# A change to a kernel

A Trainium2 kernel in Tile. Each change is traced through the code before it is run; then its result is given, and at the end why.

## The inputs

From the reference program:

~~~python
D_MODEL = 1024
BATCH = 1
SEQ = 256
DEPTH = 2
N_MIXERS = 2
N_SELF_HEADS = 12
N_MEM_HEADS = 4
HEAD_DIM = 64
SELF_WIDTH = N_SELF_HEADS * HEAD_DIM
MEM_WIDTH = N_MEM_HEADS * HEAD_DIM
MIX_WIDTH = SELF_WIDTH + MEM_WIDTH
N_MEM = 256
D_FF = -(-8 * D_MODEL // (3 * 256)) * 256
FOX_Q_BLOCK = 128
MOBA_BLOCK = 256
MOBA_TOPK = 3
MOBA_Q_CHUNK = 32
N_FOX_LAYERS = (DEPTH + 1) // 2
N_MOBA_LAYERS = DEPTH // 2
FOX_PROJ = 3 * SELF_WIDTH + N_SELF_HEADS + MEM_WIDTH
MOBA_PROJ = 3 * SELF_WIDTH + MEM_WIDTH
NEG = -1e30
RMS_EPS = 1e-6
DEPTH_2 = 1
MLA_HEADS = 16
MLA_Q_RANK = 256
MLA_KV_RANK = 256
MLA_NOPE_DIM = 64
MLA_ROPE_DIM = 32
MLA_QK_DIM = MLA_NOPE_DIM + MLA_ROPE_DIM
MLA_V_DIM = D_MODEL // MLA_HEADS
ROPE_THETA = 10000.0
DIFF_HEADS = 8
DIFF_QK_DIM = 64
DIFF_V_DIM = D_MODEL // DIFF_HEADS
N_EXPERTS = 16
CAPACITY_FACTOR = 2
EXPERT_FF = 2 * D_MODEL
Q_BLOCK = 128
EPS = 1e-6
IN_WIDTH = sum(IN_COLS)
_drawn_inputs = setup_inputs
def setup_inputs(seed=0):
    out = dict(first_inputs(seed))
    for name, value in second_inputs(seed + 1).items():
        if name != "x":
            out[name + "_2"] = value
    return out
def setup_inputs(seed=0):
    import zlib
    import numpy as np
    out = dict(_drawn_inputs(seed))
    spreads = {}
    factors = {'norm_mem': 8.0,
     'attn_norm_w_2': 3.377,
     'b_gate_2': 8.0,
     'mla_q_norm_w_2': 8.0,
     'mla_kv_norm_w_2': 8.0,
     'mla_q_hnorm_w_2': 8.0,
     'mla_k_hnorm_w_2': 8.0,
     'diff_q_hnorm_w_2': 6.173,
     'diff_k_hnorm_w_2': 5.092,
     'diff_subln_w_2': 5.149,
     'ffn_norm_w_2': 4.511}
    for name, (base, spread) in spreads.items():
        noise = np.random.default_rng([zlib.crc32(name.encode()), seed]).standard_normal(out[name].shape)
        drawn = base * np.exp(spread * noise) if base else spread * noise
        out[name] = __import__('jax').numpy.asarray(drawn.astype(out[name].dtype))
    for name, factor in factors.items():
        out[name] = (out[name] * factor).astype(out[name].dtype)
    return out
~~~

## The kernel

This version passes the check below. Parts that the changes do not touch are left out, as marked.

~~~python
from collections import deque
from contextlib import ExitStack, contextmanager
import concourse.bass as bass
import concourse.tile as tile
from concourse import mybir
from concourse._compat import with_exitstack
F32 = mybir.dt.float32
F32R = mybir.dt.float32r
I32 = mybir.dt.int32
U32 = mybir.dt.uint32
AF = mybir.ActivationFunctionType
ALU = mybir.AluOpType
AX = mybir.AxisListType
PSUM = bass.MemoryType.PSUM
S = 256
D = 1024
# ... lines 17 to 23 left out
LOWEST = -3.0e38
# ... lines 25 to 30 left out
]
TWO_PI_PARTS = [6.28125, 0.00193023681640625, 5.066394805908203e-06, 3.968374517882012e-09]
# ... lines 33 to 39 stand in the diff
UNIT = 2048
PIECE = 1024
# ... lines 42 to 49 stand in the diff
        u += [("B", "v", layer, 0, 0), ("B", "v", layer, 0, 1)]
        u += [("A", "qk", layer, p) for p in range(4)]
        u += [("N", "v1", layer)]
        u += [("A", "qk", layer, p) for p in (4, 5)]
        u += [("A", "qm", layer)]
        if layer == 0:
            u += [("A", "mk", 0), ("N", "mv", 0)]
        u += [("B", "wo", layer, n, k) for k in range(2) for n in range(2)]
        if layer == 0:
            u += [("A", "mk", 1)]
        for kind, j in ffn_order():
            u += [(kind, kind, layer, j)]
# ... lines 62 to 76 stand in the diff
        seq.append(("G", j))
        if j >= 2 and j % 2 == 0 and j < 20:
            seq.append(("D", j // 2 - 1))
    seq.append(("D", 9))
    seq.append(("D", 10))
# ... lines 82 to 84 left out
def kernel_body(ctx: ExitStack, tc: tile.TileContext, a: dict, out: bass.AP):
    nc = tc.nc
    @contextmanager
    def ahead(n=1500):
        p0 = tc.cur_priority
        tc.cur_priority = max(0, p0 - n)
        p1 = tc.cur_priority
        yield
# ... lines 93 to 99 stand in the diff
        return pd.tile([128, 512], F32, tag="d", name="pd_t")
    def pat():
        return pa.tile([128, 512], F32, tag="a", name="pa_t")
    cst = const.tile([128, C_N], F32, name="cst")
    par = const.tile([128, P_N], F32, name="par")
    ident = cst[:, C_ID:C_ID + 128]
    mask = cst[:, C_MASK:C_MASK + 256]
    nhalf = const.tile([128, 4], F32, name="nhalf")
    ones = const.tile([128, 128], F32, name="ones")
    h = const.tile([128, 2, D], F32, name="h")
    rwh = const.tile([128, 128], F32R, name="rwh")
    rwl = const.tile([128, 128], F32R, name="rwl")
    right = ctx.enter_context(ExitStack())
    xs_p = right.enter_context(tc.tile_pool(name="xs", bufs=2, side="right"))
# ... lines 114 to 121 stand in the diff
        return par[:, P_G + 8 * i:P_G + 8 * i + 8]
    def load_g(i):
        g = xs_p.tile([128, D], F32, tag="xs", name="g")
        nc.gpsimd.dma_start(out=g, in_=a["gs"][i:i + 1, :].to_broadcast([128, D]))
        return g
    def square_sum(src, acc):
        n = src.shape[-1]
        j = jk_p.tile([128, 512], F32, tag="junk", name="junk")
        nc.scalar.activation(out=j[:, :n], in_=src, func=AF.Square, accum_out=acc)
    def rsqrt_mean(dst, src, n, keep=None):
        nc.gpsimd.tensor_scalar(dst, src, 1.0 / n, EPS, ALU.mult, ALU.add)
        neg_half_power(dst)
    def neg_half_power(dst):
        nh = nhalf[:, 0:1]
        for _ in dst.shape[2:]:
            nh = nh.unsqueeze(2)
        nc.gpsimd.tensor_tensor(dst, dst, nh.to_broadcast(list(dst.shape)), op=ALU.pow)
    n_dense = len(UNITS)
    n_exp = NE * 24
# ... lines 141 to 147 stand in the diff
        e, r = divmod(i - n_dense, 24)
        if r < 8:
            return a["eg"][e, r * 128:(r + 1) * 128, :]
        if r < 16:
            return a["eu"][e, (r - 8) * 128:(r - 7) * 128, :]
        c = r - 16
        return a["ed"][e, c * 256:(c + 1) * 256, :].rearrange("(c p) n -> p c n", p=128)
    def load_next():
        i = nxt[0]
        if i >= n_dense + n_exp:
# ... lines 158 to 178 stand in the diff
        w = 768 if u[1] == "uq" else PIECE
        pieces.append((i, 0, w))
        pieces.append((i, w, w))
# ... lines 182 to 184 left out
    def emit_split():
# ... lines 186 to 194 left out
        nc.vector.tensor_tensor(lo[:, :w], src, hi[:, :w].bitcast(F32), op=ALU.subtract)
# ... lines 196 to 199 left out
    def next_piece(kind):
        k = n_used[0]
        n_used[0] += 1
        while n_split[0] <= min(k + LOOK, len(pieces) - 1):
            emit_split()
# ... lines 205 to 214 stand in the diff
        nc.tensor.matmul(o, ll, rh, start=False, stop=stop, skip_group_check=True)
    def piece_a(kind, o, xh, xl):
        hi, lo = next_piece(kind)
        for k in range(8):
            mm3(o, hi[:, k * 128:(k + 1) * 128], lo[:, k * 128:(k + 1) * 128],
                xh[:, k, :], xl[:, k, :], k == 0, k == 7)
    def piece_b(kind, os, k0, nk, n, xh, xl, first, last):
        hi, lo = next_piece(kind)
        for t in range(2):
            for k in range(nk):
                mm3(os[t], xh[:, k0 + k, t * 128:(t + 1) * 128], xl[:, k0 + k, t * 128:(t + 1) * 128],
                    hi[:, k * n:(k + 1) * n], lo[:, k * n:(k + 1) * n],
                    first and k == 0, last and k == nk - 1)
    def unit_a(kind, xh, xl, ticks=1):
        ps = pdt()
        for c in range(2):
# ... lines 231 to 241 stand in the diff
    def unit_n(kind, xh, xl, ticks=1):
        ps = pdt()
        os = [ps[:, 0:256], ps[:, 256:512]]
        hl = [next_piece(kind), next_piece(kind)]
        for t in range(2):
            for k in range(8):
                hi, lo = hl[k // 4]
                o = (k % 4) * 256
                mm3(os[t], xh[:, k, t * 128:(t + 1) * 128], xl[:, k, t * 128:(t + 1) * 128],
                    hi[:, o:o + 256], lo[:, o:o + 256], k == 0, k == 7)
            tick(ticks)
# ... lines 253 to 257 left out
    def feed_split(banks, g, xh, xl, cs=range(8)):
# ... lines 259 to 277 left out
        rs = st_p.tile([128, 2], F32, tag="rs", name="rs")
# ... lines 279 to 281 left out
    def row_bcast(rs):
        dg = jk_p.tile([128, 2, 128], F32, tag="diag", name="dg")
        ps = pat()
# ... lines 285 to 287 left out
        rb = rb_p.tile([128, S], F32, tag="rb", name="rb")
# ... lines 289 to 292 left out
        st = small()
        for t in range(2):
            row_squares(h[:, t, :], t, st)
        rs = row_scale(st)
        return rs
    def scaled(dst, ps, rb, n=2):
        nc.vector.tensor_tensor(dst, ps.rearrange("p (c s) -> p c s", c=n), rb.unsqueeze(1).to_broadcast([128, n, S]),
                                op=ALU.mult)
    def w_out(hh, hl, ticks=1):
# ... lines 302 to 315 left out
    def full_pair(score_ops, scale, v_ops, sink, kpart):
        st = {}
        def s_stage():
            ss = [pat(), pat()]
# ... lines 320 to 335 left out
            for j in range(2):
                for t in range(2):
                    q = 2 * j + t
                    nc.scalar.activation(out=p[:, j, t, :], in_=ss[j][:, t * 256:(t + 1) * 256], func=AF.Exp,
                                         bias=m[:, 4 + q:5 + q], scale=sc[j][t], accum_out=m[:, 8 + q:9 + q])
# ... lines 341 to 346 left out
        def t_stage():
# ... lines 348 to 360 left out
        def v_stage():
# ... lines 362 to 369 left out
    def causal_pair(p_i, e_r, ftx, qt, kt_, v, hh, hl):
        st = {}
        def s_stage():
            ss = [pat(), pat()]
            for j in range(2):
                hd = 2 * p_i + j
# ... lines 376 to 394 left out
            for j in range(2):
                for t in range(2):
                    q = 2 * j + t
                    nc.scalar.activation(out=p[:, j, cols[t]], in_=p[:, j, cols[t]], func=AF.Exp,
                                         bias=m[:, 4 + q:5 + q], scale=0.125, accum_out=m[:, 8 + q:9 + q])
# ... lines 400 to 405 left out
        def t_stage():
# ... lines 407 to 417 left out
        def v_stage():
# ... lines 419 to 430 left out
        return [s_stage, t_stage, v_stage]
    pipe = []
    def push(stages):
        if pipe:
            s0 = pipe.pop()
            side.append(stages[0])
            side.append(s0[1])
            side.append(s0[2])
        else:
            side.append(stages[0])
        pipe.append(stages)
    def flush():
        if pipe:
            s0 = pipe.pop()
            side.append(s0[1])
# ... lines 446 to 461 stand in the diff
        def mem_norm(layer):
            banks = [pat() for _ in range(4)]
            st = small()
            for t in range(2):
                raw = xs_p.tile([128, D], F32, tag="xs", name="raw")
# ... lines 467 to 470 left out
            feed_split(banks, gcol(G_MEM + layer), mh, ml)
            if layer == 0:
# ... lines 473 to 475 left out
                mem_r.append(rm)
# ... lines 477 to 483 left out
        def mem_v():
            ps = unit_n("mv", mh, ml)
            for t in range(2):
                nc.scalar.activation(out=mv[:, t, :], in_=ps[:, t * 256:(t + 1) * 256], func=AF.Copy,
                                     scale=mem_r[0][:, t:t + 1])
        def forget_bias(rs):
# ... lines 490 to 499 left out
            rb = row_bcast(rs)
# ... lines 501 to 509 left out
            f = xs_p.tile([128, D], F32, tag="xs", name="f")[0:64, 0:384]
# ... lines 511 to 520 left out
            f = xs_p.tile([128, D], F32, tag="xs", name="f")[0:64, 0:384]
# ... lines 522 to 534 left out
        def attention(layer, rs, rb):
# ... lines 536 to 538 left out
            if rb is None:
                rb = row_bcast(rs)
# ... lines 541 to 549 left out
            for t in range(2):
                nc.scalar.activation(out=v[:, t, 512:768], in_=ps[:, t * 256:(t + 1) * 256], func=AF.Copy,
                                     scale=rs[:, t:t + 1])
# ... lines 553 to 569 left out
        def ffn(layer, rs):
            acc = [[pdt() for _ in range(2)] for _ in range(2)]
            hid = {}
            for kind, j in ffn_order():
                if kind == "G":
# ... lines 575 to 577 left out
                    if j == 0:
                        rb = row_bcast(rs)
# ... lines 580 to 614 left out
        rs = norm_feed(None, gcol(G_MIX), xh, xl)
        rb = forget_bias(rs)
        for layer in range(2):
            if layer == 1:
                alibi_bias()
            acc = attention(layer, rs, rb)
            with ahead():
                rs = norm_feed(acc, gcol(G_FFN + layer), xh, xl)
# ... lines 623 to 625 left out
            if layer == 0:
                with ahead():
                    rs = norm_feed(acc, gcol(G_MIX + 1), xh, xl)
                rb = None
# ... lines 630 to 637 stand in the diff
            feed_sum(acc, g2, xh, xl)
        gf = load_g(G_FINAL)
        st, st2 = small(), small()
        rs = b2.tile([128, 4], F32, name="rs2")
        with ahead(400):
# ... lines 643 to 648 left out
            nc.gpsimd.tensor_tensor(rs[:, 2:4], st2[:, 0:2], st2[:, 2:4], op=ALU.add)
            nc.gpsimd.tensor_tensor(rs[:, 2:4], rs[:, 2:4], r1, op=ALU.mult)
            nc.gpsimd.tensor_tensor(rs[:, 2:4], rs[:, 2:4], r1, op=ALU.mult)
            rsqrt_mean(rs[:, 2:4], rs[:, 2:4], D)
# ... lines 653 to 668 left out
        def split_int(src, n, nm):
            both = xs_p.tile([128, 512], I32, tag="xs", name=nm + "i")
# ... lines 671 to 680 left out
        dist = b2.tile([128, 2, S], F32, name="dist")
        dl = xs_p.tile([128, D], F32, tag="xs", name="dl")[:, 0:S]
        for t in range(2):
            nc.vector.tensor_scalar(dist[:, t, :], kh_f, qh_f[:, t:t + 1], 4096.0, op0=ALU.subtract, op1=ALU.mult)
# ... lines 685 to 690 stand in the diff
            o = 64 + i * 128
            nc.vector.tensor_tensor_reduce(lj, row[:, o:o + 64], row[:, o + 64:o + 128], 1.0, 0.0,
                                           ALU.mult, ALU.add, lam[:, i:i + 1])
        nc.scalar.activation(out=lam[:, 0:2], in_=lam[:, 0:2], func=AF.Exp)
        nc.vector.tensor_tensor(lam[:, 2:3], lam[:, 0:1], lam[:, 1:2], op=ALU.subtract)
        nc.vector.tensor_scalar(lam[:, 2:3], lam[:, 2:3], 0.2, None, op0=ALU.add)
# ... lines 697 to 699 left out
        for t in range(2):
            nc.vector.tensor_scalar(ang[:, t, :], cst[:, C_INV:C_INV + 16], pqf[:, t:t + 1], None, op0=ALU.mult)
        kq = tmp.tile([128, 2, 16], F32, name="kq")
        nc.vector.tensor_scalar(kq, ang, INV_TWO_PI, MAGIC, op0=ALU.mult, op1=ALU.add)
        nc.vector.tensor_scalar(kq, kq, MAGIC, None, op0=ALU.subtract)
# ... lines 705 to 712 left out
        nc.vector.tensor_scalar(cs, cs, -2.0, 1.0, op0=ALU.mult, op1=ALU.add)
# ... lines 714 to 721 left out
        hbg = b2.tile([128, 16], F32, name="hbg")
        nc.vector.tensor_scalar(hbg, par[:, P_BG:P_BG + 16], 0.5, None, op0=ALU.mult)
        nc.vector.tensor_scalar(sub, par[:, P_SUB:P_SUB + 1], 0.8, None, op0=ALU.mult)
        krh = at_p.tile([128, 256], F32R, tag="PT", name="krh")
# ... lines 726 to 732 stand in the diff
        for t in range(2):
# ... lines 734 to 742 left out
        for t in range(2):
# ... lines 744 to 747 left out
            cs_t.append(c)
        ps = pdt()
        for k in range(8):
            mm3(ps[0:32, 0:S], krh[:, k * 32:(k + 1) * 32], krl[:, k * 32:(k + 1) * 32],
# ... lines 752 to 763 stand in the diff
                nc.scalar.activation(out=sq, in_=ps[t], func=AF.Square)
                nc.vector.tensor_reduce(st[:, t * 8:t * 8 + 8], sq.rearrange("p (h d) -> p h d", d=64), axis=AX.X, op=ALU.add)
                nc.gpsimd.tensor_tensor(st[:, t * 8:t * 8 + 8], st[:, t * 8:t * 8 + 8],
# ... lines 767 to 774 stand in the diff
                    dn = at_p.tile([128, 512], F32, tag="dn", name="dn")
                    rows.append(dn)
                    nc.vector.tensor_tensor(dn.rearrange("p (h d) -> p h d", d=64), ps[t].rearrange("p (h d) -> p h d", d=64),
                                            st[:, 16 + t * 8:24 + t * 8].unsqueeze(2).to_broadcast([128, 8, 64]), op=ALU.mult)
            def turn():
                for t in range(2):
                    tp = pat()
                    for c in range(4):
# ... lines 783 to 790 stand in the diff
                nc.tensor.transpose(ps[:, t * 128:(t + 1) * 128], cs_t[t][:, c * 128:(c + 1) * 128], ident)
            w = par[:, P_QN + c:P_QN + c + 1]
            nc.scalar.activation(out=ch[:, c, :], in_=ps[:, 0:256], func=AF.Copy, scale=w)
            nc.vector.scalar_tensor_tensor(cl[:, c, :], ps[:, 0:256], w, ch[:, c, :].bitcast(F32),
                                           op0=ALU.mult, op1=ALU.subtract)
# ... lines 796 to 798 left out
        ps = pat()
# ... lines 800 to 803 left out
        def rope(dst, src, tab, n, t1, t2):
            nc.vector.tensor_tensor(t1, src, tab[:, 0:1, :].to_broadcast([128, n, 32]), op=ALU.mult)
            nc.vector.tensor_tensor(t2, src, tab[:, 1:2, :].to_broadcast([128, n, 32]), op=ALU.mult)
            nc.vector.tensor_tensor(dst[:, :, 0:16], t1[:, :, 0:16], t2[:, :, 16:32], op=ALU.subtract)
            nc.vector.tensor_tensor(dst[:, :, 16:32], t2[:, :, 0:16], t1[:, :, 16:32], op=ALU.add)
        for t in range(2):
            square_sum(kro[:, t, :], krs[:, t:t + 1])
            tt = xs_p.tile([128, 2, 16, 32], F32, tag="xs", name="tt")
            t1, t2 = tt[:, 0], tt[:, 1]
            rope(krr[:, t:t + 1, :], kro[:, t:t + 1, :], rt[:, t, 1], 1, t1[:, 0:1, :], t2[:, 0:1, :])
# ... lines 814 to 820 stand in the diff
            hs = slice(4 * gi, 4 * gi + 4)
# ... lines 822 to 828 left out
            for t in range(2):
                nc.scalar.copy(q_tm[:, t, hs, :].rearrange("p h d -> p (h d)"), ps[t][:, 0:384])
                sq = xs_p.tile([128, 512], F32, tag="xs", name="sq")
                nc.scalar.activation(out=sq[:, 0:384], in_=ps[t][:, 0:384], func=AF.Square)
                nc.vector.tensor_reduce(sqs[:, 0, t, hs], sq[:, 0:384].rearrange("p (h d) -> p h d", d=96), axis=AX.X, op=ALU.add)
# ... lines 834 to 841 stand in the diff
            rope(q_tm[:, t, :, 64:96], q_tm[:, t, :, 64:96], rt[:, t, 0], 16, tt[:, 0], tt[:, 1])
        def scale_keys(gi):
            hs = slice(4 * gi, 4 * gi + 4)
            rk = scl[:, 2, :, hs].unsqueeze(3)
            nc.vector.tensor_tensor(k_tm[:, :, hs, 0:64], k_tm[:, :, hs, 0:64], rk.to_broadcast([128, 2, 4, 64]), op=ALU.mult)
            nc.vector.tensor_tensor(k_tm[:, :, hs, 64:96], krr.unsqueeze(2).to_broadcast([128, 2, 4, 32]),
                                    rk.to_broadcast([128, 2, 4, 32]), op=ALU.mult)
        for gi in range(4):
            hs = slice(4 * gi, 4 * gi + 4)
# ... lines 851 to 857 left out
            for t in range(2):
                kv = ps[t].rearrange("p (h c d) -> p h c d", h=4, c=2)
                nc.scalar.copy(v_tm[:, t, hs, :], kv[:, :, 1, :])
                nc.vector.tensor_copy(k_tm[:, t, hs, 0:64], kv[:, :, 0, :])
                sq = xs_p.tile([128, 512], F32, tag="xs", name="sq")
                nc.scalar.activation(out=sq[:, 0:256].rearrange("p (h d) -> p h d", d=64), in_=kv[:, :, 0, :], func=AF.Square)
                nc.vector.tensor_reduce(sqs[:, 1, t, hs], sq[:, 0:256].rearrange("p (h d) -> p h d", d=64), axis=AX.X, op=ALU.add)
                nc.gpsimd.tensor_scalar(scl[:, 2, t, hs], sqs[:, 1, t, hs], 1.0 / 96, krs[:, 2 + t:3 + t], ALU.mult, ALU.add)
            neg_half_power(scl[:, 2, :, hs])
# ... lines 867 to 873 stand in the diff
                for nm, src, col in (("q", q_tm, P_QH), ("k", k_tm, P_KH)):
# ... lines 875 to 880 left out
                    if nm == "q":
                        nc.scalar.activation(out=d, in_=ps[0:96, :], func=AF.Copy, scale=par[0:96, col:col + 1])
# ... lines 883 to 887 left out
            def v_ops(j, t):
                return v_tm[:, t, 2 * p + j, :]
            sc = [[scl[:, 0, t, 2 * p + j:2 * p + j + 1] for t in range(2)] for j in range(2)]
            nsc = scl[:, 1, :, 2 * p:2 * p + 2].rearrange("p t j -> p j t")
            def sink(o):
                nc.scalar.copy(omT[:, p, :], o)
            s_, t__, v_ = full_pair(score, (sc, nsc), v_ops, sink, 96)
            return [prep, s_, t__, v_]
        merged = []
        def diff_head(hd):
            st = {}
            def s_stage():
                ss = [pat(), pat()]
                for t in range(2):
                    for j in range(2):
                        r = slice(64 * j, 64 * j + 64)
                        nc.tensor.matmul(ss[j][:, t * 256:(t + 1) * 256], dqT[r, hd, t * 128:(t + 1) * 128],
# ... lines 905 to 920 stand in the diff
                    nc.vector.tensor_scalar(p[:, 1, t, :], p[:, 1, t, :], m[:, 16 + t:17 + t], None, op0=ALU.mult)
                    nc.vector.scalar_tensor_tensor(p[:, 0, t, :], p[:, 0, t, :], m[:, 12 + t:13 + t], p[:, 1, t, :],
                                                   op0=ALU.mult, op1=ALU.subtract)
                st["p"] = p
            def t_stage():
# ... lines 926 to 934 left out
            def v_stage():
                pt = st["pt"]
                o = pat()
                for t in range(2):
                    for kt in range(2):
                        nc.tensor.matmul(o[:, t * 128:(t + 1) * 128], pt[:, kt, t * 128:(t + 1) * 128],
                                         dv[:, kt, hd * 128:(hd + 1) * 128], start=kt == 0, stop=kt == 1,
# ... lines 942 to 944 left out
                    square_sum(o[:, t * 128:(t + 1) * 128], m[:, t:t + 1])
# ... lines 946 to 953 stand in the diff
                for t in range(2):
# ... lines 955 to 966 stand in the diff
            for i, it in enumerate(items):
                for k, f in enumerate(it):
                    slots[2 * i + 2 * k].append((k, f))
# ... lines 970 to 1010 stand in the diff
        return acc
# ... lines 1012 to 1075 left out
        ps = pat()
# ... lines 1077 to 1081 left out
        ps = pat()
# ... lines 1083 to 1085 left out
    def choose(ps, rs, aff, oh):
        m = small()
        nc.vector.tensor_reduce(m[:, 0:2], ps[:, 0:2 * NE].rearrange("p (t e) -> p t e", t=2), axis=AX.X, op=ALU.max,
                                negate=True)
        nc.vector.tensor_tensor(m[:, 0:2], m[:, 0:2], rs, op=ALU.mult)
        for t in range(2):
            nc.scalar.activation(out=aff[:, t, :], in_=ps[:, t * NE:(t + 1) * NE], func=AF.Exp, bias=m[:, t:t + 1],
                                 scale=rs[:, t:t + 1], accum_out=m[:, 2 + t:3 + t])
# ... lines 1094 to 1096 left out
        ps = pat()
# ... lines 1098 to 1113 left out
        ps = pat()
# ... lines 1115 to 1135 left out
    if True:
        with ExitStack() as s1:
            sp_p = s1.enter_context(tc.tile_pool(name="sp", bufs=LOOK + 2))
            at_p = s1.enter_context(tc.tile_pool(name="at", bufs=2))
            with ExitStack() as s2:
                b1 = s2.enter_context(tc.tile_pool(name="b1", bufs=1))
                hd_p = s2.enter_context(tc.tile_pool(name="hd", bufs=5))
                sg_p = s2.enter_context(tc.tile_pool(name="sg", bufs=2))
                acc = block_one()
            with ExitStack() as s2:
                b2 = s2.enter_context(tc.tile_pool(name="b2", bufs=1))
                big = s2.enter_context(tc.tile_pool(name="big", bufs=1))
                tmp = s2.enter_context(tc.tile_pool(name="tmp", bufs=1))
# ... lines 1149 to 1154 stand in the diff
        while nxt[0] < n_dense + N_SLOTS - N_LATE[1]:
            load_next()
        moe = ctx.enter_context(tc.tile_pool(name="moe", bufs=1))
        moe1 = ctx.enter_context(tc.tile_pool(name="moe1", bufs=1))
        h2 = moe.tile([128, 2, D], F32, name="h2")
        aff = moe.tile([128, 2, NE], F32, name="aff")
        oh = moe.tile([128, 2, NE, CAP], F32, name="oh")
        with right:
            mt = right.enter_context(tc.tile_pool(name="mt", bufs=1, side="right"))
            ones_r = mt.tile([NE, S], F32, name="ones_r")
            nc.vector.memset(ones_r, 1.0)
            hp = moe1.tile([128, 2, 8, S], F32R, tag="X", name="hp")
# ... lines 1167 to 1177 left out
        late[1] = ctx.enter_context(tc.tile_pool(name="late1", bufs=N_LATE[1], side="right", reuse_waits="tile"))
        while nxt[0] < n_dense + N_SLOTS:
            load_next()
        xeT = moe1.tile([128, 8, NE * CAP], F32, tag="X", name="xeT")
# ... lines 1182 to 1184 left out
def _constants(np):
    cst = np.zeros((128, C_N), np.float32)
    cst[:, C_ID:C_ID + 128] = np.eye(128, dtype=np.float32)
    i = np.arange(128)
    cst[:, C_MASK + 128:C_MASK + 256] = np.where(i[:, None] >= i[None, :], 0.0, NEG)
    for hd in range(NSELF):
        cst[hd, C_E + hd] = -8.0
# ... lines 1192 to 1197 stand in the diff
    alibi[0:NSELF] = -slopes[:, None] * pos[None, :]
    alibi[32:32 + NSELF] = alibi[0:NSELF]
    return {"cst": cst, "alibi": alibi}
def _layout(np, inputs):
    x = {k: np.ascontiguousarray(v) for k, v in inputs.items()}
    n = len(UNITS)
    wd = np.zeros((n, 128, UNIT), np.float32)
    def a_unit(c0, c1):
        return np.stack([c.reshape(8, 128, 128).transpose(1, 0, 2) for c in (c0, c1)], axis=1).reshape(128, UNIT)
    def b_unit(w, nn, k):
        return w[k * 512:(k + 1) * 512, nn * 512:(nn + 1) * 512].reshape(4, 128, 512).transpose(1, 0, 2).reshape(128, UNIT)
    def n_unit(w):
        return w.reshape(8, 128, 256).transpose(1, 0, 2).reshape(128, UNIT)
# ... lines 1211 to 1237 left out
        elif name in ("cq", "dq", "dk", "dv"):
            wd[i] = b_unit(w2[:, at[name]:at[name] + 1024], u[3], u[4])
        elif name in ("gm", "gd"):
# ... lines 1241 to 1279 left out
def kernel(**inputs):
# ... lines 1281 to 1286 left out
    arrays, args = {}, {}
    for name, v in {**_constants(_np), **_layout(_np, inputs)}.items():
        v = _np.ascontiguousarray(v)
        arrays[f"in_{name}_dram"] = v
        args[name] = nc.dram_tensor(f"in_{name}_dram", v.shape, _mybir.dt.from_np(v.dtype), kind="ExternalInput").ap()
# ... lines 1292 to 1296 left out
~~~

## The check

Each version is built for the chip and then run in the instruction-level simulator with its race detector on. The run must end, and the outputs must be finite and agree with the reference within bounds. A version can fail by a data race, a semaphore race, a deadlock, NaN or inf, wrong values, a read of memory that it has not written, or a refusal by the build. The simulator fills memory that was never written with NaN and refuses most reads of bytes that still belong to an earlier tile. Tile gives a tile its slot at its first write; tiles of one tag take their slots in the order in which the code first writes them, while other ready work may be reordered; a deadlock over slots is found when the kernel is built.

## Change 1, to the kernel above

~~~diff
--- before.py
+++ after.py
@@ -33,7 +33,8 @@
 INV_TWO_PI = 0.15915494309189535
 MAGIC = 12582912.0
 C_ID, C_MASK, C_E, C_IOTA, C_INV = 0, 128, 384, 396, 428
-C_N = 444
+C_DQ = 444
+C_N = 460
 P_BG, P_QN, P_KVN, P_QH, P_KH, P_DQ, P_DK, P_SUB, P_BF, P_G = 0, 16, 18, 20, 21, 22, 23, 24, 25, 26
 P_N = P_G + 72
 G_MIX, G_MEM, G_FFN, G_FINAL, G_ATT2, G_FFN2 = 0, 2, 4, 6, 7, 8
@@ -42,8 +43,13 @@
 RING = 3
 LOOK = 2
 N_T8 = 8
+FREED = 0, 5, 6, 7, 2, 3, 1, 4
 N_LATE = 6, 3
 N_SLOTS = RING + N_T8 + sum(N_LATE)
+FIRST = "dv", 0
+SEQ = [("dq", 0), ("dk", 0), ("gd", 0), ("dq", 1), ("dk", 1), ("gd", 1), ("dv", 1), ("gd", 2), ("gd", 3)]
+SEQ += [("gm", j) for j in range(4)]
+TICKS = 3, 2
 def dense_units():
     u = []
     for layer in range(2):
@@ -62,15 +68,15 @@
         if layer == 0:
             u += [("N", "mv", 1)]
     u += [("B", "cq", 2, 0, 0), ("B", "cq", 2, 0, 1)]
-    u += [("B", "dq", 2, 0, 0), ("B", "dq", 2, 0, 1)]
+    u += block_units(*FIRST)
     u += [("U", "uq", 2, 0), ("U", "uq", 2, 1)]
     u += [("U", "ukv", 2, 0), ("U", "ukv", 2, 1)]
-    u += [("B", "dq", 2, 1, 0), ("B", "dq", 2, 1, 1)]
-    u += [("B", "dk", 2, n, k) for n in range(2) for k in range(2)]
-    u += [("B", "dv", 2, n, k) for n in range(2) for k in range(2)]
-    u += [("A", k, 2, j) for j in range(4) for k in ("gm", "gd")]
+    for kind, n in SEQ:
+        u += block_units(kind, n)
     u += [("B", "wo", 2, n, k) for k in range(2) for n in range(2)]
     return u
+def block_units(kind, n):
+    return [("A", kind, 2, n)] if kind[0] == "g" else [("B", kind, 2, n, 0), ("B", kind, 2, n, 1)]
 def ffn_order():
     seq = []
     for j in range(22):
@@ -93,7 +99,7 @@
         tc.cur_priority = p0 + tc.cur_priority - p1
     const = ctx.enter_context(tc.tile_pool(name="const", bufs=1))
     ring_p = ctx.enter_context(tc.tile_pool(name="ring", bufs=RING))
-    t8_p = ctx.enter_context(tc.tile_pool(name="t8", bufs=N_T8))
+    t8_p = ctx.enter_context(tc.tile_pool(name="t8", bufs=1))
     pd = ctx.enter_context(tc.tile_pool(name="pd", bufs=4, space=PSUM))
     pa = ctx.enter_context(tc.tile_pool(name="pa", bufs=4, space=PSUM))
     def pdt():
@@ -114,8 +120,8 @@
     jk_p = right.enter_context(tc.tile_pool(name="jk", bufs=1, side="right"))
     st_p = right.enter_context(tc.tile_pool(name="st", bufs=4, side="right"))
     rb_p = right.enter_context(tc.tile_pool(name="rb", bufs=2, side="right"))
-    def t8(dtype, name):
-        return t8_p.tile([128, 8, S], dtype, tag="T", name=name)
+    def t8(slot, dtype, name, shape=(8, S)):
+        return t8_p.tile([128, *shape], dtype, tag=f"T{slot}", name=name)
     def small(n=16):
         return st_p.tile([128, n], F32, tag=f"st{n}", name="st")
     def gcol(i):
@@ -141,7 +147,7 @@
     ring = {}
     nxt = [0]
     late = [None, None]
-    t8_free = [None]
+    t8_free = [False]
     def unit_src(i):
         if i < n_dense:
             return a["wd"][i]
@@ -158,21 +164,17 @@
             return
         j = i - n_dense
         slot = j % N_SLOTS if j >= 0 else 0
-        if (slot >= RING and t8_free[0] is None) or (slot >= RING + N_T8 and late[slot >= N_SLOTS - N_LATE[1]] is None):
+        if (slot >= RING and not t8_free[0]) or (slot >= RING + N_T8 and late[slot >= N_SLOTS - N_LATE[1]] is None):
             return
         nxt[0] += 1
         if slot < RING:
             t = ring_p.tile([128, UNIT], F32, tag="ring", name="w")
         elif slot < RING + N_T8:
-            t = t8_p.tile([128, UNIT], F32, tag="T", name="wt")
+            t = t8(FREED[slot - RING], F32, "wt", (UNIT,))
         else:
             t = late[slot >= N_SLOTS - N_LATE[1]].tile([128, UNIT], F32, tag="ring", name="wx")
         dst = t if not (j >= 0 and j % 24 >= 16) else t.rearrange("p (c n) -> p c n", c=2)
-        ins = nc.sync.dma_start(out=dst, in_=unit_src(i))
-        if RING <= j < RING + N_T8:
-            tc.add_manual_dep(getattr(ins, "ins", ins), t8_free[0],
-                              mybir.DependencyInfo(mybir.DependencyClass.Sync, mybir.DependencyReason.DATA),
-                              reason="the last tile of the attention has its slot")
+        nc.sync.dma_start(out=dst, in_=unit_src(i))
         ring[i] = t
     pieces = []
     for i, u in enumerate(UNITS):
@@ -205,10 +207,23 @@
         assert UNITS[pieces[k][0]][1] == kind, (kind, UNITS[pieces[k][0]])
         return split.pop(k)
     side = deque()
+    later = []
+    done = set()
     def tick(n=1):
+        for it in list(later):
+            it[0] -= 1
+            if it[0] <= 0:
+                later.remove(it)
+                it[1]()
         for _ in range(n):
             if side:
-                side.popleft()()
+                f = side[0]
+                if isinstance(f, tuple):
+                    if not all(k in done for k in f[1]):
+                        return
+                    f = f[0]
+                side.popleft()
+                f()
     def mm3(o, lh, ll, rh, rl, start, stop):
         nc.tensor.matmul(o, lh, rh, start=start, stop=False, skip_group_check=True)
         nc.tensor.matmul(o, lh, rl, start=False, stop=False, skip_group_check=True)
@@ -231,11 +246,9 @@
             piece_a(kind, ps[:, c * 256:(c + 1) * 256], xh, xl)
             tick(ticks)
         return ps
-    def block_b(kind, xh, xl, ticks=1, mid=()):
+    def block_b(kind, xh, xl, ticks=1):
         ps = [pdt(), pdt()]
         for q in range(4):
-            if q >= 2 and len(mid) > q - 2:
-                mid[q - 2]()
             piece_b(kind, ps, 2 * q, 2, 512, xh, xl, q == 0, q == 3)
             tick(ticks)
         return ps
@@ -446,16 +459,16 @@
             side.append(s0[2])
     def block_one():
         e_r = b1.tile([128, NSELF], F32R, name="e_r")
-        xh = t8(F32R, "xh")
-        xl = t8(F32R, "xl")
-        mh = t8(F32R, "mh")
-        ml = t8(F32R, "ml")
-        hh = t8(F32R, "hh")
-        hl = t8(F32R, "hl")
+        xh = t8(0, F32R, "xh")
+        xl = t8(1, F32R, "xl")
+        mh = t8(2, F32R, "mh")
+        ml = t8(3, F32R, "ml")
+        hh = t8(4, F32R, "hh")
+        hl = t8(5, F32R, "hl")
         qk_t = b1.tile([128, NPAIR, 2, S], F32, name="qk_t")
         qt, kt = qk_t[:, :, 0, :], qk_t[:, :, 1, :]
-        v = t8_p.tile([128, 2, 768], F32, tag="T", name="v")
-        mem_t = t8(F32, "mem_t")
+        v = t8(6, F32, "v", (2, 768))
+        mem_t = t8(7, F32, "mem_t")
         qm, mk, mv = mem_t[:, 0:2, :], mem_t[:, 2:4, :], mem_t[:, 4:6, :]
         ftx = b1.tile([128, 384], F32R, name="ftx")
         mem_r = []
@@ -630,8 +643,8 @@
                 mem_v()
         return acc
     def block_two(acc):
-        xh = t8(F32R, "xh2")
-        xl = t8(F32R, "xl2")
+        xh = t8(2, F32R, "xh2")
+        xl = t8(3, F32R, "xl2")
         g2 = b2.tile([128, 8], F32, name="g2")
         nc.vector.tensor_tensor(g2, gcol(G_FINAL), gcol(G_ATT2), op=ALU.mult)
         with ahead():
@@ -685,6 +698,7 @@
             nc.vector.tensor_scalar(dl, kl_f, ql_f[:, t:t + 1], None, op0=ALU.subtract)
             nc.vector.tensor_tensor(dist[:, t, :], dist[:, t, :], dl, op=ALU.add)
         nc.scalar.activation(out=dist.rearrange("p t k -> p (t k)"), in_=dist.rearrange("p t k -> p (t k)"), func=AF.Abs)
+        nc.vector.tensor_scalar(dist, dist, -1.0, None, op0=ALU.mult)
         lam = b2.tile([128, 4], F32, name="lam")
         lj = tmp.tile([128, 64], F32, name="lj")
         for i in range(2):
@@ -726,7 +740,7 @@
         krl = at_p.tile([128, 256], F32R, tag="PT", name="krl")
         nc.scalar.copy(krh, kr)
         nc.vector.tensor_tensor(krl, kr, krh.bitcast(F32), op=ALU.subtract)
-        chl = t8(F32R, "chl")
+        chl = t8(4, F32R, "chl")
         ch, cl = chl[:, 0:4, :], chl[:, 4:8, :]
         ps = block_b("cq", xh, xl)
         st = small()
@@ -752,12 +766,10 @@
                 xh[:, k, :], xl[:, k, :], k == 0, k == 7)
         krT = jk_p.tile([128, S], F32, tag="krT", name="krT")[0:32, :]
         nc.scalar.copy(krT, ps[0:32, 0:S])
-        dqT = t8(F32, "dqT")
-        dkT = t8(F32, "dkT")
-        dv = t8_p.tile([128, 2, D], F32, tag="T", name="dv")
-        def diff_mm(kind, mid=()):
-            return block_b(kind, xh, xl, mid=mid)
-        def diff_post(ps, n, dst, pw, mul):
+        dqT = t8(5, F32, "dqT")
+        dkT = t8(6, F32, "dkT")
+        dv = t8(7, F32, "dv", (2, D))
+        def diff_post(dst_name, ps, n, dst, pw, mul):
             st = small(32)
             for t in range(2):
                 sq = xs_p.tile([128, 512], F32, tag="xs", name="sq")
@@ -767,8 +779,10 @@
                                         rs[:, 2 + t:3 + t].to_broadcast([128, 8]), op=ALU.mult)
             rsqrt_mean(st[:, 16:32], st[:, 0:16], 64)
             for t in range(2):
-                nc.gpsimd.tensor_scalar(st[:, 16 + t * 8:24 + t * 8], st[:, 16 + t * 8:24 + t * 8], rs[:, t:t + 1], mul,
-                                        ALU.mult, ALU.mult)
+                nc.gpsimd.tensor_scalar(st[:, 16 + t * 8:24 + t * 8], st[:, 16 + t * 8:24 + t * 8], rs[:, t:t + 1], None,
+                                        ALU.mult)
+                if mul is not None:
+                    nc.gpsimd.tensor_tensor(st[:, 16 + t * 8:24 + t * 8], st[:, 16 + t * 8:24 + t * 8], mul, op=ALU.mult)
             rows = []
             def scale_rows():
                 for t in range(2):
@@ -783,8 +797,24 @@
                         nc.tensor.transpose(tp[:, c * 128:(c + 1) * 128], rows[t][:, c * 128:(c + 1) * 128], ident)
                     nc.scalar.activation(out=dst[:, 4 * n:4 * n + 4, t * 128:(t + 1) * 128],
                                          in_=tp.rearrange("p (c s) -> p c s", c=4), func=AF.Copy, scale=par[:, pw:pw + 1])
-            return scale_rows, turn
-        dq0t = diff_post(diff_mm("dq"), 0, dqT, P_DQ, 0.125)
+                done.add((dst_name, n))
+            later.append([2, scale_rows])
+            later.append([3, turn])
+        dq_mul = [cst[:, C_DQ + 8 * n:C_DQ + 8 * n + 8] for n in range(2)]
+        def dense_block(kind, n, ticks):
+            if kind[0] == "g":
+                gate_block(kind, n, ticks)
+                return
+            ps = block_b(kind, xh, xl, ticks)
+            if kind == "dv":
+                for t in range(2):
+                    nc.scalar.activation(out=dv[:, t, n * 512:(n + 1) * 512], in_=ps[t], func=AF.Copy, scale=rs[:, t:t + 1])
+                done.add((kind, n))
+            elif kind == "dq":
+                diff_post(kind, ps, n, dqT, P_DQ, dq_mul[n])
+            else:
+                diff_post(kind, ps, n, dkT, P_DK, None)
+        dense_block(*FIRST, 1)
         for c in range(4):
             ps = pat()
             for t in range(2):
@@ -814,7 +844,7 @@
         nc.gpsimd.tensor_scalar(krs[:, 2:4], krs[:, 0:2], 1.0 / 96, EPS, ALU.mult, ALU.add)
         q_tm = big.tile([128, 2, 16, 96], F32, tag="big0", name="q_tm")
         k_tm = big.tile([128, 2, 16, 96], F32, tag="big1", name="k_tm")
-        v_tm = t8_p.tile([128, 2, 16, 64], F32, tag="T", name="v_tm")
+        v_tm = t8(0, F32, "v_tm", (2, 16, 64))
         sqs = b2.tile([128, 2, 2, 16], F32, name="sqs")
         scl = b2.tile([128, 3, 2, 16], F32, name="scl")
         for gi in range(4):
@@ -834,8 +864,6 @@
             rsqrt_mean(sqs[:, 0, :, hs], sqs[:, 0, :, hs], 96)
             for i, f in enumerate((96 ** -0.5, -(96 ** -0.5))):
                 nc.gpsimd.tensor_scalar(scl[:, i, :, hs], sqs[:, 0, :, hs], f, None, ALU.mult)
-            if gi >= 2:
-                dq0t[gi - 2]()
             tick()
         for t in range(2):
             tt = xs_p.tile([128, 2, 16, 32], F32, tag="xs", name="tt")
@@ -867,7 +895,7 @@
             if gi:
                 scale_keys(gi - 1)
             tick()
-        omT = t8(F32, "omT")
+        omT = t8(1, F32, "omT")
         def mla_pair(p):
             t_ = {}
             def prep():
@@ -905,16 +933,17 @@
                                          dkT[r, hd, :], start=True, stop=True)
                 p = at_p.tile([128, 2, 2, 256], F32, tag="P", name="P")
                 m = small(24)
+                slope = 2.0 ** -(hd + 1)
                 for j in range(2):
-                    nc.vector.scalar_tensor_tensor(
-                        p[:, j].rearrange("p t k -> p (t k)"), dist.rearrange("p t k -> p (t k)"),
-                        -(2.0 ** -(hd + 1)), ss[j], op0=ALU.mult, op1=ALU.add)
-                nc.vector.tensor_reduce(m[:, 0:4], p.rearrange("p j t k -> p (j t) k"), axis=AX.X, op=ALU.max, negate=True)
+                    for t in range(2):
+                        nc.vector.tensor_tensor_reduce(p[:, j, t, :], ss[j][:, t * 256:(t + 1) * 256], dist[:, t, :], 1.0,
+                                                       LOWEST, ALU.add, ALU.max, m[:, 2 * j + t:2 * j + t + 1])
+                nc.vector.tensor_scalar(m[:, 4:8], m[:, 0:4], -slope, None, op0=ALU.mult)
                 for j in range(2):
                     for t in range(2):
                         q = 2 * j + t
-                        nc.scalar.activation(out=p[:, j, t, :], in_=p[:, j, t, :], func=AF.Exp,
-                                             bias=m[:, q:q + 1], accum_out=m[:, 8 + q:9 + q])
+                        nc.scalar.activation(out=p[:, j, t, :], in_=p[:, j, t, :], func=AF.Exp, scale=slope,
+                                             bias=m[:, 4 + q:5 + q], accum_out=m[:, 8 + q:9 + q])
                 nc.vector.reciprocal(m[:, 12:16], m[:, 8:12])
                 nc.vector.tensor_scalar(m[:, 16:18], m[:, 14:16], lam[:, 2:3], None, op0=ALU.mult)
                 for t in range(2):
@@ -946,8 +975,8 @@
                 rsqrt_mean(m[:, 2:4], m[:, 0:2], 128)
                 ot = tq.tile([128, 256], F32, tag="ot", name="ot")
                 for t in range(2):
-                    nc.vector.tensor_scalar(ot[:, t * 128:(t + 1) * 128], o[:, t * 128:(t + 1) * 128],
-                                            m[:, 2 + t:3 + t], None, op0=ALU.mult)
+                    nc.scalar.activation(out=ot[:, t * 128:(t + 1) * 128], in_=o[:, t * 128:(t + 1) * 128], func=AF.Copy,
+                                         scale=m[:, 2 + t:3 + t])
                 st["ot"] = ot
             def o_stage():
                 ps = pat()
@@ -955,12 +984,10 @@
                     nc.tensor.transpose(ps[:, t * 128:(t + 1) * 128], st["ot"][:, t * 128:(t + 1) * 128], ident)
                 od = tq.tile([128, S], F32, tag="ot", name="od")
                 nc.scalar.activation(out=od, in_=ps[:, 0:256], func=AF.Copy, scale=sub)
-                nc.vector.scalar_tensor_tensor(od, gates[:, hd, :], 1.0, od, op0=ALU.add, op1=ALU.mult)
-                nc.vector.tensor_tensor(od, od, omT[:, hd, :], op=ALU.add)
-                nc.scalar.activation(out=merged[0][:, hd, :], in_=od, func=AF.Copy, scale=0.5)
-                nc.vector.scalar_tensor_tensor(merged[1][:, hd, :], od, 0.5, merged[0][:, hd, :].bitcast(F32),
-                                               op0=ALU.mult, op1=ALU.subtract)
-            return [s_stage, t_stage, v_stage, o_stage]
+                nc.vector.scalar_tensor_tensor(gates[:, hd, :], gates[:, hd, :], 1.0, od, op0=ALU.add, op1=ALU.mult)
+                done.add(("od", hd))
+            nh = hd // 4
+            return [(s_stage, [("dq", nh), ("dk", nh)]), t_stage, (v_stage, [("dv", nh)]), (o_stage, [("gd", hd // 2)])]
         def schedule(items):
             n = max(2 * i + 2 * k for i, it in enumerate(items) for k in range(len(it))) + 1
             slots = [[] for _ in range(n)]
@@ -970,41 +997,39 @@
             for s in slots:
                 for _, f in sorted(s, key=lambda q: -q[0]):
                     side.append(f)
+        def gate_block(kind, j, ticks):
+            if kind == "gm" and not merged:
+                while len(side) > n_diff:
+                    tick()
+                merged.append(big.tile([128, 8, S], F32R, tag="big0", name="gh2"))
+                merged.append(big.tile([128, 8, S], F32R, tag="big1", name="gl2"))
+            ps = unit_a(kind, xh, xl, ticks)
+            zg = xs_p.tile([128, 2, S], F32, tag="xs", name="zg")
+            scaled(zg, ps, rb)
+            for c in range(2):
+                ci = 2 * j + c
+                if kind == "gd":
+                    nc.scalar.activation(out=gates[:, ci, :], in_=zg[:, c, :], func=AF.Tanh, scale=0.5,
+                                         bias=hbg[:, 8 + ci:9 + ci])
+                else:
+                    while ("od", ci) not in done:
+                        tick()
+                    gt = zg[:, c, :]
+                    nc.scalar.activation(out=gt, in_=gt, func=AF.Tanh, scale=0.5, bias=hbg[:, ci:ci + 1])
+                    nc.vector.scalar_tensor_tensor(gt, gt, 1.0, omT[:, ci, :], op0=ALU.add, op1=ALU.mult)
+                    nc.vector.tensor_tensor(gt, gt, gates[:, ci, :], op=ALU.add)
+                    nc.scalar.activation(out=merged[0][:, ci, :], in_=gt, func=AF.Copy, scale=0.5)
+                    nc.vector.scalar_tensor_tensor(merged[1][:, ci, :], gt, 0.5, merged[0][:, ci, :].bitcast(F32),
+                                                   op0=ALU.mult, op1=ALU.subtract)
+            done.add((kind, j))
         schedule([mla_pair(p) for p in range(8)])
-        per = -(-len(side) // 24)
-        diff_tail = []
-        def blk(f, *args):
-            f(*args)
-        turn = (lambda: scale_keys(3),)
-        for kind, n, dst, pw, mul in (("dq", 1, dqT, P_DQ, 0.125), ("dk", 0, dkT, P_DK, 1.0), ("dk", 1, dkT, P_DK, 1.0)):
-            turn = diff_post(diff_mm(kind, turn), n, dst, pw, mul)
-        for n in range(2):
-            ps = block_b("dv", xh, xl, 2, () if n else turn)
-            for t in range(2):
-                nc.scalar.activation(out=dv[:, t, n * 512:(n + 1) * 512], in_=ps[t], func=AF.Copy, scale=rs[:, t:t + 1])
         schedule([diff_head(i) for i in range(8)])
+        n_diff = 32
         rb = row_bcast(rs[:, 0:2])
-        gates = t8(F32, "gates")
-        merged.append(big.tile([128, 8, S], F32R, tag="big0", name="gh2"))
-        merged.append(big.tile([128, 8, S], F32R, tag="big1", name="gl2"))
-        for j in range(4):
-            for kind in ("gm", "gd"):
-                ps = unit_a(kind, xh, xl, 2)
-                zg = xs_p.tile([128, 2, S], F32, tag="xs", name="zg")
-                scaled(zg, ps, rb)
-                for c in range(2):
-                    ci = 2 * j + c
-                    if kind == "gm":
-                        gt = zg[:, c, :]
-                    else:
-                        gt = gates[:, ci, :]
-                    bc = ci + (8 if kind == "gd" else 0)
-                    ins = nc.scalar.activation(out=gt, in_=zg[:, c, :], func=AF.Tanh, scale=0.5,
-                                               bias=hbg[:, bc:bc + 1])
-                    if kind == "gd" and ci == 0:
-                        t8_free[0] = getattr(ins, "ins", ins).name
-                    if kind == "gm":
-                        nc.vector.scalar_tensor_tensor(omT[:, ci, :], gt, 1.0, omT[:, ci, :], op0=ALU.add, op1=ALU.mult)
+        gates = t8(4, F32, "gates")
+        later.append([2, lambda: scale_keys(3)])
+        for kind, n in SEQ:
+            dense_block(kind, n, TICKS[len(side) <= n_diff])
         acc = w_out(merged[0], merged[1], 2)
         while side:
             tick()
@@ -1149,6 +1174,7 @@
                 tq = s2.enter_context(tc.tile_pool(name="tq", bufs=2))
                 qk_p = s2.enter_context(tc.tile_pool(name="qk", bufs=2))
                 acc = block_two(acc)
+                t8_free[0] = True
                 while nxt[0] < n_dense + RING + N_T8:
                     load_next()
         late[0] = ctx.enter_context(tc.tile_pool(name="late", bufs=N_LATE[0], reuse_waits="tile"))
@@ -1192,6 +1218,7 @@
         cst[32 + hd, C_E + hd] = -8.0
     cst[:, C_IOTA:C_IOTA + CAP] = np.arange(1, CAP + 1)
     cst[:, C_INV:C_INV + 16] = np.array(INV_FREQ, np.float32)
+    cst[:, C_DQ:C_DQ + 16] = 0.125 * 2.0 ** (1 + np.arange(16) // 2)
     slopes = (2.0 ** (-8.0 * np.arange(1, NSELF + 1) / NSELF)).astype(np.float32)
     pos = np.concatenate([np.arange(128), np.arange(256)]).astype(np.float32)
     alibi = np.zeros((64, 384), np.float32)
~~~

### Trace

1. Hunks in order.
- Constants: `C_DQ = 444`, `C_N = 460`; `cst` grows 16 columns.
- `FREED`, `FIRST`, `SEQ`, `TICKS` added.
- `dense_units`: the block-two unit order follows `FIRST` and `SEQ`.
- `t8_p` becomes `bufs=1` with tags `T0`..`T7`; `load_next` uses `FREED`; the manual dependency goes.
- `tick` gains `later`, `done` and gated tuples; `block_b` loses `mid`.
- Tags: xh 0, xl 1, mh 2, ml 3, hh 4, hl 5, v 6, mem_t 7; xh2 2, xl2 3, chl 4, dqT 5, dkT 6, dv 7, v_tm 0, omT 1, gates 4.
- `dist` negated; `diff_post` multiplies by `dq_mul` and defers `scale_rows` and `turn`.
- Diff `s_stage` uses `tensor_tensor_reduce` and `scale=slope`; `ot` moves to ScalarE; `o_stage` writes `gates`.
- `schedule` now receives tuples; `gate_block` and the `SEQ` loop replace the old loops.

2. Unit order. After cq: dv0 (2 units), uq, ukv, then `SEQ`. The code calls `dense_block(*FIRST, 1)` after cq and the krT part, then `SEQ` in order. The kinds match the assert in `next_piece`. Counts are unchanged: 12 B units, 8 A units.

3. Arithmetic. Old: exp(0.125·qk − slope·dist − max). New: `C_DQ` entry i is 0.125·2^(1+i//2). Column 8n+g covers 64-wide group g; head hd = 4n + g//2 = i//2, so the factor is 0.125/slope. Then p = 0.125·qk/slope − |dist|, and exp(slope·p − slope·max) equals the old value. For hd = 7 the factor is 32, a power of two, so exact. `mul` is [128, 8] against `st[:, 16+t*8:24+t*8]`, SBUF operands on GpSimd: legal. Merge: 0.5·((1+gm)·omT + (1+gd)·od), the old sum. The reduce takes one PSUM input, `ss[j]`, and one SBUF input, within the one-PSUM-input rule of the Trainium skill's page PSUM — Partial Sum Buffer.

4. Tags. Each block-two tile except `gates` follows a block-one tile that is finished or older. xh2 and xl2 take mh and ml, last read by `mem_v`. `gates` follows `chl`, whose readers (uq, ukv) are written before `SEQ`. Expert tiles on `FREED` are created after `block_two` returns, so each follows its tag's last attention tile; that replaces the removed manual dependency. Eight slots of 8 KiB as before.

5. Queue contents. `schedule` sorts on `-q[0]` only, so tuples are never compared. For 4-stage items, slot s holds (i, k) with i + k = s/2, high k first. Order per group g: v(g−3), t(g−2), s(g−1), prep(g). MLA gives 32 entries, diff 32, `n_diff = 32` agrees. MLA positions: 1 prep0; 2 s0, 3 prep1; 4 t0, 5 s1, 6 prep2; 7 v0, 8 t1, 9 s2, 10 prep3; 11 v1, 12 t2, 13 s3, 14 prep4; 15 v2, 16 t3, 17 s4, 18 prep5; 19 v3, 20 t4, 21 s5, 22 prep6; 23 v4, 24 t5, 25 s6, 26 prep7; 27 v5, 28 t6, 29 s7; 30 v6, 31 t7; 32 v7.

6. Is `k_tm` scaled before it is read? `scale_keys(3)` covers heads 12..15, read by prep6 (22) and prep7 (26). `later.append([2, ...])` fires at the second tick of dq0, before entry 4. The order holds; prep0 and prep1 read heads 0..3, already scaled.

7. Tick by tick, `TICKS[False] = 3`.
- dq0: 4 ticks, entries 1..12, 52 left. `diff_post` queues `scale_rows` and `turn`.
- dk0: entries 13..24. Tick 2 runs dq0's `scale_rows`, tick 3 its `turn`. 40 left.
- gd0: 2 ticks, entries 25..30; tick 2 runs dk0's `scale_rows`. 34 left.
- dq1: ticks 3; tick 1 runs dk0's `turn`, then 31, 32 and diff s0 (dq0, dk0 done).

8. Pool `pd` has 4 slots. Does a deferred `scale_rows` hold a bank that the next matmuls need? Allocation order: dq0 (2), dk0 (2), gd0 (1), dq1 (2), dk1 (2), gd1 (1), dv1 (2). While dk0 writes, dq0's two are live: 4 in total. gd0 needs one of dq0's, freed by `scale_rows` at dk0 tick 2, a VectorE op that needs only dq0 and `dn` slots. gd0's tick 2 frees dk0's; dq1 then has room. dk1 with dq1 live: 4, after `scaled(zg, ps, rb)` frees gd0's. gd1 and dv1 repeat the pattern. No bank waits on a later matmul.

9. Tag `dn`, 2 slots in `at_p`. dq0's rows are written at dk0 tick 2, read at tick 3. dk0's rows at gd0 tick 2, read at dq1 tick 1. dq1's at dk1 tick 2 and 3; dk1's at gd1 tick 2 and dv1 tick 1. Each pair is consumed before the next is written. Tag `st32` has 4 slots with two live.

10. Diff order: s0; t0, s1; v0, t1, s2; o0, v1, t2, s3; o1, v2, t3, s4; o2, v3, t4, s5; and so on.
- dq1 ticks 2..4: (t0, s1, v0), (t1, s2, o0), (v1, t2, s3). dv0 and gd0 are done. 22 left.
- dk1, ticks 2: (o1, v2), (t3, stop at s4: dk1 missing), stop, stop. 19 left.
- gd1: both ticks stop.
- dv1: tick 1 runs dk1's `turn`, then s4, o2 (gd1 done); (v3, t4); (s5, o3); stop at v4 until dv1 is done. 13 left.
- gd2: (v4, t5), (s6, stop at o4). gd3: (o4, v5), (t6, s7). 6 left: o5, v6, t7, o6, v7, o7.
During the s4 stall, s3's P tile waits no longer than t3; v3 waits on s4 with t3's `pt` alone live in its tag besides t4's. The relative order of stages is that of the passing queue, so the two-slot rotation of `ot`/`od` keeps its sequence: `od` is now released by the `gates` update instead of by the merge.

11. Reads before writes. `gates[:, hd]` is written by gd block hd//2 before o_stage, by its gate. gm0: `merged` is empty, `len(side)` ≤ 32, so `gh2`/`gl2` are made after all preps have read `q_tm`, `k_tm`. Its ticks run o5, v6, t7, o6; gm1 runs v7, o7. `("od", ci)` is done for each ci when needed, so the `while` never spins with `zg` live. `omT` is complete at entry 32. `w_out` reads `merged` after gm3; the empty queue makes its ticks no-ops.

12. Neighbours. `rb` is made before `SEQ` and lives to gm3; `rb_p` has 2 slots, and no printed line allocates another in between. `square_sum` and the new `ot` copies read bank `o` on the same engine. The negate follows `Abs` on the same tile, ordered by Tile's dependency. The reduce's `m` output feeds the next VectorE op through a tracked tile. The bodies of `t_stage` are left out.

13. No certain fault was found. The riskiest parts are the slot cycles over `pd` and `dn` from deferred work, closed by the `later` counts 2 and 3 in steps 8 and 9, and the early reads of `dkT` and `gates`, closed by the tuple gates. The builder's acceptance of `tensor_tensor_reduce` with add and max remains a smaller risk. The forecast is a pass.

Verdict before the run: it passes the check (chance of passing: 72 in 100).

### Result

The version passed the check.

## Why change 1 passed

A near version read memory that it had not written, or went out of bounds:

~~~text
RuntimeError: Attempt to read data for sbuf tensor gates_8091 (id: 989) accessed memory that's potentially conflicting with
  - chl_6719 (line 121, id: 797)
~~~

From that version to this one (the hunks that bear on the fault; 6 others are left out):

~~~diff
--- before.py
+++ after.py
@@ -45,7 +45,10 @@
 N_T8 = 8
 FREED = 0, 5, 6, 7, 2, 3, 1, 4
-GD_TICKS = 6
 N_LATE = 6, 3
 N_SLOTS = RING + N_T8 + sum(N_LATE)
+FIRST = "dv", 0
+SEQ = [("dq", 0), ("dk", 0), ("gd", 0), ("dq", 1), ("dk", 1), ("gd", 1), ("dv", 1), ("gd", 2), ("gd", 3)]
+SEQ += [("gm", j) for j in range(4)]
+TICKS = 3, 2
 def dense_units():
     u = []
@@ -205,8 +208,21 @@
         return split.pop(k)
     side = deque()
+    later = []
+    done = set()
     def tick(n=1):
+        for it in list(later):
+            it[0] -= 1
+            if it[0] <= 0:
+                later.remove(it)
+                it[1]()
         for _ in range(n):
             if side:
-                side.popleft()()
+                f = side[0]
+                if isinstance(f, tuple):
+                    if not all(k in done for k in f[1]):
+                        return
+                    f = f[0]
+                side.popleft()
+                f()
     def mm3(o, lh, ll, rh, rl, start, stop):
         nc.tensor.matmul(o, lh, rh, start=start, stop=False, skip_group_check=True)
@@ -962,6 +986,7 @@
                 nc.scalar.activation(out=od, in_=ps[:, 0:256], func=AF.Copy, scale=sub)
                 nc.vector.scalar_tensor_tensor(gates[:, hd, :], gates[:, hd, :], 1.0, od, op0=ALU.add, op1=ALU.mult)
-                turned.add(hd)
-            return [s_stage, t_stage, v_stage, o_stage]
+                done.add(("od", hd))
+            nh = hd // 4
+            return [(s_stage, [("dq", nh), ("dk", nh)]), t_stage, (v_stage, [("dv", nh)]), (o_stage, [("gd", hd // 2)])]
         def schedule(items):
             n = max(2 * i + 2 * k for i, it in enumerate(items) for k in range(len(it))) + 1
@@ -973,41 +998,37 @@
                 for _, f in sorted(s, key=lambda q: -q[0]):
                     side.append(f)
+        def gate_block(kind, j, ticks):
+            if kind == "gm" and not merged:
+                while len(side) > n_diff:
+                    tick()
+                merged.append(big.tile([128, 8, S], F32R, tag="big0", name="gh2"))
+                merged.append(big.tile([128, 8, S], F32R, tag="big1", name="gl2"))
+            ps = unit_a(kind, xh, xl, ticks)
+            zg = xs_p.tile([128, 2, S], F32, tag="xs", name="zg")
+            scaled(zg, ps, rb)
+            for c in range(2):
+                ci = 2 * j + c
+                if kind == "gd":
+                    nc.scalar.activation(out=gates[:, ci, :], in_=zg[:, c, :], func=AF.Tanh, scale=0.5,
+                                         bias=hbg[:, 8 + ci:9 + ci])
+                else:
+                    while ("od", ci) not in done:
+                        tick()
+                    gt = zg[:, c, :]
+                    nc.scalar.activation(out=gt, in_=gt, func=AF.Tanh, scale=0.5, bias=hbg[:, ci:ci + 1])
+                    nc.vector.scalar_tensor_tensor(gt, gt, 1.0, omT[:, ci, :], op0=ALU.add, op1=ALU.mult)
+                    nc.vector.tensor_tensor(gt, gt, gates[:, ci, :], op=ALU.add)
+                    nc.scalar.activation(out=merged[0][:, ci, :], in_=gt, func=AF.Copy, scale=0.5)
+                    nc.vector.scalar_tensor_tensor(merged[1][:, ci, :], gt, 0.5, merged[0][:, ci, :].bitcast(F32),
+                                                   op0=ALU.mult, op1=ALU.subtract)
+            done.add((kind, j))
         schedule([mla_pair(p) for p in range(8)])
-        per = -(-len(side) // 24)
-        diff_tail = []
-        def blk(f, *args):
-            f(*args)
-        turn = (lambda: scale_keys(3),)
-        for kind, n, dst, pw, mul in (("dq", 1, dqT, P_DQ, dq_mul[1]), ("dk", 0, dkT, P_DK, None), ("dk", 1, dkT, P_DK, None)):
-            turn = diff_post(diff_mm(kind, turn), n, dst, pw, mul)
-        for n in range(2):
-            ps = block_b("dv", xh, xl, 2, () if n else turn)
-            for t in range(2):
-                nc.scalar.activation(out=dv[:, t, n * 512:(n + 1) * 512], in_=ps[t], func=AF.Copy, scale=rs[:, t:t + 1])
         schedule([diff_head(i) for i in range(8)])
+        n_diff = 32
         rb = row_bcast(rs[:, 0:2])
         gates = t8(4, F32, "gates")
-        merged.append(big.tile([128, 8, S], F32R, tag="big0", name="gh2"))
-        merged.append(big.tile([128, 8, S], F32R, tag="big1", name="gl2"))
-        for kind, ticks in (("gd", GD_TICKS), ("gm", 2)):
-            for j in range(4):
-                ps = unit_a(kind, xh, xl, ticks)
-                zg = xs_p.tile([128, 2, S], F32, tag="xs", name="zg")
-                scaled(zg, ps, rb)
-                for c in range(2):
-                    ci = 2 * j + c
-                    if kind == "gd":
-                        nc.scalar.activation(out=gates[:, ci, :], in_=zg[:, c, :], func=AF.Tanh, scale=0.5,
-                                             bias=hbg[:, 8 + ci:9 + ci])
-                    else:
-                        while ci not in turned:
-                            tick()
-                        gt = zg[:, c, :]
-                        nc.scalar.activation(out=gt, in_=gt, func=AF.Tanh, scale=0.5, bias=hbg[:, ci:ci + 1])
-                        nc.vector.scalar_tensor_tensor(gt, gt, 1.0, omT[:, ci, :], op0=ALU.add, op1=ALU.mult)
-                        nc.vector.tensor_tensor(gt, gt, gates[:, ci, :], op=ALU.add)
-                        nc.scalar.activation(out=merged[0][:, ci, :], in_=gt, func=AF.Copy, scale=0.5)
-                        nc.vector.scalar_tensor_tensor(merged[1][:, ci, :], gt, 0.5, merged[0][:, ci, :].bitcast(F32),
-                                                       op0=ALU.mult, op1=ALU.subtract)
+        later.append([2, lambda: scale_keys(3)])
+        for kind, n in SEQ:
+            dense_block(kind, n, TICKS[len(side) <= n_diff])
         acc = w_out(merged[0], merged[1], 2)
         while side:
~~~

The weak place is `o_stage`, which reads `gates[:, hd, :]` from the `side` queue. The ticks of `unit_a` run queued stages before the block's own Tanh writes `gates[:, ci, :]`. Tile takes dependencies from code order, so a read traced first gets no writer. That rule comes from the code and the message: tag `T4` then still holds `chl`.

The entry `(o_stage, [("gd", hd // 2)])` closes this. `tick` returns while `not all(k in done for k in f[1])`, and `done.add((kind, j))` follows both Tanh writes. By hand count the gate acts in gd2, where o4 reaches the queue head and waits until gd3.

The near version had no gate, and `GD_TICKS = 6`. By hand count (not run), three blocks at 1 per tick and two `dv` blocks at 2 per tick pop 12 + 16 = 28 of the 32 MLA entries. The remaining 4 precede the diff stages, where o0 is seventh, so o0 is entry 11. The first gd unit pops 2 × 6 = 12 entries before its Tanh. The message names `gates_8091` against `chl_6719` but not the instruction; the only other printed read of `gates`, in the gm merge, is traced after all four gd units, so the reader is an `o_stage`'s `scalar_tensor_tensor`, and by the count o0's is the first. The simulator pass settles nothing about the chip.

The trace in hindsight. The forecast was right. Steps 10 and 11 decided it; their queue counts (22, 19, 13, 6 left) recount correctly, including the stop at o4.

Step 9, "4 slots with two live": in the printed code order one is live, since dq0's `scale_rows` runs before dk0's `small(32)`. Step 10, "besides t4's": t4 follows v3 in the queue, so t3's `pt` is alone; the tag itself rests on the left-out `t_stage`. Step 10 also closed the `ot`/`od` rotation on the passing queue's order, and step 12's claim on `rb` covers printed lines only.

The pass settles the builder's acceptance of `tensor_tensor_reduce` with add and max, and the `pd` and `dn` slot cycles.

To carry over. When stages are deferred into a queue that ticks drain inside other blocks, count the pops by hand. Check that each stage reading a tile in a reused slot is traced after that tile's write, or is held by a gate set after the write.
